# A change to a kernel

A Trainium2 kernel in raw Bass. Each change is traced through the code before it is run; then its result is given, and at the end why.

## The inputs

From the reference program:

~~~python
D_MODEL = 1024
BATCH = 1
SEQ = 256
DEPTH = 2
EPS = 1e-6
ROPE_THETA = 10000.0
NEG_INF = -1e30
D_FF = 2816
N_BRANCH = 3
MIX_WIDTH = 512
MLA_HEADS = 8
MLA_Q_RANK = 256
MLA_KV_RANK = 128
MLA_NOPE = 64
MLA_ROPE = 32
MLA_V = 64
MLA_QK = MLA_NOPE + MLA_ROPE
ATTN_BLOCK_Q = 128
GDN_HEADS = 4
GDN_DK = 128
GDN_DV = 128
GDN_CONV = 4
GDN_CHUNK = 64
MOBA_HEADS = 8
MOBA_DH = 64
MOBA_BLOCK = 256
MOBA_TOPK = 3
MOBA_QCHUNK = 64
IN_SPLITS = (
    MLA_Q_RANK,
    MLA_KV_RANK,
    MLA_ROPE,
    GDN_HEADS * GDN_DK,
    GDN_HEADS * GDN_DK,
    GDN_HEADS * GDN_DV,
    GDN_HEADS,
    GDN_HEADS,
    GDN_HEADS * GDN_DV,
    3 * MOBA_HEADS * MOBA_DH,
    N_BRANCH * D_MODEL,
)
D_IN = sum(IN_SPLITS)
SC_GROUPS = 8
SC_WIDTH = 512
SC_WIDTH_CONV = 3
CF_GROUPS = 8
CF_WIDTH = 512
CF_WIDTH_CONV = 31
EV_IN = 3 * SC_WIDTH + 2 * CF_WIDTH
EV_OUT_IN = SC_WIDTH + CF_WIDTH
LRU_HEADS = 8
LRU_WIDTH = 512
LRU_BLOCK = LRU_WIDTH // LRU_HEADS
LRU_CONV = 4
LRU_C = 8.0
def setup_inputs(seed=0):
    out = dict(first_inputs(seed))
    for name, value in second_inputs(seed + 1).items():
        if name != "x":
            out[name + "_2"] = value
    return out
def setup_inputs(seed=0):
    import zlib
    import numpy as np
    out = dict(_drawn_inputs(seed))
    spreads = {}
    factors = {'ffa_norm': 2.938,
     'mla_cq_norm': 8.0,
     'mla_ckv_norm': 8.0,
     'mla_q_norm': 8.0,
     'mla_k_norm': 8.0,
     'gdn_out_norm': 4.845,
     'moba_q_norm': 8.0,
     'moba_k_norm': 8.0,
     'ffb_norm': 3.761,
     'ev_cf_conv_b_2': 20.542,
     'ev_cf_ln_g_2': 21.388,
     'ev_cf_ln_b_2': 64.0,
     'od_lru_conv_b_2': 200.0,
     'od_lru_ba_2': 200.0,
     'od_lru_bx_2': 200.0,
     'od_q_norm_g_2': 143.672,
     'od_k_norm_g_2': 154.743,
     'ffn_conv_b_2': 64.0,
     'mix_norm_g_2': 2.86,
     'ffn_norm_g_2': 8.0,
     'od_lru_wa_2': 47.504,
     'od_lru_wx_2': 29.104,
     'od_lru_lam_2': 48.304,
     'od_lru_conv_w_2': 8.0}
    for name, (base, spread) in spreads.items():
        noise = np.random.default_rng([zlib.crc32(name.encode()), seed]).standard_normal(out[name].shape)
        drawn = base * np.exp(spread * noise) if base else spread * noise
        out[name] = jnp.asarray(drawn.astype(out[name].dtype))
    for name, factor in factors.items():
        out[name] = (out[name] * factor).astype(out[name].dtype)
    return out
~~~

## The kernel

This version passes the check below. Parts that the changes do not touch are left out, as marked.

~~~python
from contextlib import ExitStack
import numpy as np
import concourse.bass as bass
from concourse import mybir
F32 = mybir.dt.float32
F32R = mybir.dt.float32r
ACT = mybir.ActivationFunctionType
ALU = mybir.AluOpType
AX = mybir.AxisListType
PART = 128
TOK = 256
TT = TOK // PART
# ... lines 13 to 22 left out
AHEAD = SLOTS - 1
# ... lines 24 to 40 left out
DIL_BANK = (6, 2, 0, 6, 6)
# ... lines 42 to 48 left out
def plan():
# ... lines 50 to 72 left out
    run("od_out", 6)
# ... lines 74 to 78 left out
def order():
# ... lines 80 to 83 left out
    def group(key, count, first=0):
        return [AT[key] + first + i for i in range(count)]
# ... lines 86 to 95 left out
        take(("z", l), group(("z", l), 4))
        gates = group(("gates_a", l), 8) + group(("gates_b", l), 8) + group(("gates_c", l), 8)
        take(("gates", l), gates[:EARLY_GATES])
        take(("up", l), [AT["up", l] + 2, AT["up", l], AT["up", l] + 1])
        take(("late_gates", l), gates[EARLY_GATES:])
        for n, name in ((1, "branch_gdn"), (2, "branch_moba"), (0, "branch_mla")):
            take((name, l), [AT["branch", l] + 3 * dp + n for dp in range(4)])
        take(("out", l), group(("out", l), 8))
        ffn(("ffb", l))
    for key, count in (("ev_in", 20), ("ev_out", 8)):
        take(key, group(key, count))
    ffn(("ffn", 0))
    take("lru_in", group("lru_in", 8))
    take("dil_in", [u for g in DIL_ORDER for u in group("dil_in", 4 if g < 4 else 2, 4 * g)])
    take("od_out", group("od_out", 6))
# ... lines 111 to 117 stand in the diff
    at, n = {}, 0
    for name, width in items:
        at[name] = (n, n + width)
        n += width
    return at, n
HALVED, N_HALVED = columns(
    [(("gconv", l), 48) for l in range(DEPTH)] + [(("gout", l), 1) for l in range(DEPTH)]
    + [("cfconv", 4 * CFK), ("lng", 4), ("lnb", 4), ("lru_ba", 4), ("lru_bx", 4)]
    + [(("fconv", i), 4 * FT) for i in range(DEPTH)])
WHOLE, N_WHOLE = columns(
    [((n, l), 8) for n in ("ffa", "mix", "ffb", "mix2", "ffn2") for l in range(DEPTH)]
    + [(("cgain", l), 3) for l in range(DEPTH)]
    + [((n, l), w) for n, w in (("mlaq", LD), ("mlak", LD), ("mobaq", MD), ("mobak", MD), ("alog", GH), ("dtb", GH))
       for l in range(DEPTH)]
    + [("scconv", 12), ("cfbias", 4), ("lruconv", 16), ("lrubias", 4), ("lam", 4), ("dilq", DD), ("dilk", DD)])
# ... lines 133 to 179 left out
    def sig(self, l, step):
        self.done += 1
        assert self.at(l, step)[1] == self.done, (l, step)
        return self.sem, 1
# ... lines 184 to 195 left out
DVE2_STEPS = ["cen0", "cen1", "lnvar", "lndiag", "ysc_lo0", "ysc_lo1", "yb0", "yb1", "o2_0", "o2_1", "o2_lo0", "o2_lo1", "lamz", "dg", "xc", "sp4", "xin", "gin", "dgcol", "m2", "dvark", "dk", "dvarq", "ylru", "ylru_lo"]
ACT2_STEPS = ["cf0", "cf1", "lnsq0", "lnsq1", "ysc_hi0", "ysc_hi1", "lnth0", "lnth1", "o2_hi0", "o2_hi1", "spe", "lgsq", "rth", "ith", "a", "tq", "gth", "mult", "ksq", "qsq", "kT", "qT", "ylru_hi"]
POOL2_STEPS = ["lnrs", "drsk", "drsq"]
def build(nc, stream, params, consts, late_in, x_in, out):
    with ExitStack() as ctx:
# ... lines 201 to 219 left out
        ps = ctx.enter_context(nc.psum_tensor("ps", [PART, 8, 512], F32))
# ... lines 221 to 225 left out
        hi_ready, split_ready, unit_used = sem("hi_ready"), sem("split_ready"), sem("unit_used")
# ... lines 227 to 248 left out
        PE, DV, AC, PO = pe_ev[0], dve_ev[0], act_ev[0], pool_ev[0]
        PE2, DV2 = Events(sem("pe_step2"), PE2_STEPS), Events(sem("dve_step2"), DVE2_STEPS)
# ... lines 251 to 259 left out
        d_ptps, d_pt, d_o, d_hi, d_lo = sem("d_ptps"), sem("d_pt"), sem("d_o"), sem("d_hi"), sem("d_lo")
# ... lines 261 to 281 left out
        def bank(b, lo=0, hi=512):
# ... lines 283 to 292 left out
        def flat(ap):
            return ap.rearrange("p a b -> p (a b)")
# ... lines 295 to 324 left out
        tmpf = flat(tmp[:, :, :])
# ... lines 326 to 383 left out
        thr, thi, aa = gr(2200, 4, TOK), gr(3224, 4, TOK), gr(4248, 4, TOK)
        tqb, gin = tmp[:, 0:4, :], tmp[:, 4:8, :]
        block = ctx.enter_context(nc.Block())
        @block.sync
        def _(sp):
# ... lines 389 to 394 left out
            def load(u):
                sp.wait_ge(split_ready, u - RAW + 1)
                j = u - POS["od_out"]
                if 0 <= j < 4:
                    lo = AT["od_out"]
# ... lines 400 to 437 left out
        def _(act):
# ... lines 439 to 443 left out
            def split(u, j=0):
                if u >= UNITS:
                    return
                act.wait_ge(raw_loaded[u % RAW], 16 * (u // RAW + 1 + 2 * j))
                if u >= SLOTS:
                    act.wait_ge(unit_used, u - SLOTS + 1 + 6 * j)
                nc.scalar.activation(w_hi[:, u % SLOTS, :], raw[:, u % RAW, :], ACT.Copy).then_inc(hi_ready, 1)
            def token_squares(t, scratch):
                act.wait_ge(x_ready, 4 * t)
                for j in range(TT):
                    nc.scalar.activation(flat(scratch[:, 4 * j:4 * j + 4, :]), x[:, j, :], ACT.Square, accum_out=sc[:, j:j + 1]).then_inc(sq_ready, 1)
# ... lines 455 to 468 left out
            def ffn_norm(t, gain):
# ... lines 470 to 490 left out
                if t == NORMS - 1:
                    token_squares(t, gates)
                    for b in range(4):
                        act.wait_ge(h_ready, 8 * t + 2 * b + 2)
                        nc.scalar.activation(flat(tmp[:, 2 * b:2 * b + 2, :]), bank(TURN[b]), ACT.Copy).then_inc(xg_copied, 1)
# ... lines 496 to 500 left out
            def low_half(p, u_end, j=0):
                act.wait_ge(unit_used, u_end + 6 * j)
                nc.scalar.activation(glo, ps[:, 4 + 2 * p:6 + 2 * p, TOK:512], ACT.Copy).then_inc(lo_copied, 1)
            def gu_high(F, p, used, j=0):
                act.wait_ge(gu_ready, F + 1 + 2 * j)
                if used:
                    act.wait_ge(unit_used, used + 6 * j)
# ... lines 508 to 554 left out
            def gate_tile(l, i):
                act.wait_ge(unit_used, gate_at(l, i) + 1)
# ... lines 557 to 571 left out
            def o_high(g, chunk):
                act.wait_ge(o_ready, g + 1)
                nc.scalar.activation(a_hi[:, chunk, :], bank(4 + g % 2, 0, TOK), ACT.Copy).then_inc(o_hi, 1)
            def attention(l, kind, chunk, scale, rs=None):
                n0 = 8 * l + 4 * kind
                for j in range(4):
# ... lines 578 to 590 left out
                    o_high(n0 + j, chunk + j)
# ... lines 592 to 595 left out
            def mixer(l):
# ... lines 597 to 599 left out
                act.wait_ge(unit_used, POS["small", l] + 4)
# ... lines 601 to 613 left out
                act.wait_ge(unit_used, POS["moba_q", l] + 4)
# ... lines 615 to 620 left out
                for p in range(6):
                    u = POS["gdn", l] + 2 * p
                    split(u + AHEAD); split(u + 1 + AHEAD)
                    act.wait_ge(unit_used, u + 2)
# ... lines 625 to 643 left out
                def moba_copy(g):
                    act.wait_ge(unit_used, POS["moba", l] + 4 * g)
# ... lines 646 to 658 left out
                nc.scalar.activation(flat(tmp[:, :, :]), flat(y[:, 0:8, :]), ACT.Square).then_inc(*AC.sig(l, "gsq"))
# ... lines 660 to 672 left out
                def z_tile(q):
                    act.wait_ge(unit_used, POS["z", l] + 2 * q + 2)
                    nc.scalar.activation(flat(zs[:, 2 * q:2 * q + 2, :]), bank(6 + q), ACT.Tanh, scale=0.5).then_inc(z_th, 1)
# ... lines 676 to 678 left out
                for m in range(1, LEVELS):
# ... lines 680 to 684 left out
                    if m == 1:
# ... lines 686 to 688 left out
                        nc.scalar.activation(sA, flat(mqkv[:, 0:2, :]), ACT.Square)
                        nc.scalar.activation(sB, flat(mqkv[:, 2:4, :]), ACT.Square).then_inc(*AC.sig(l, "mobasq"))
# ... lines 691 to 704 left out
                nc.scalar.activation(flat(kTm), ps[:, 2:4, :], ACT.Copy)
# ... lines 706 to 711 left out
                nc.scalar.activation(flat(qTm), ps[:, 0:2, :], ACT.Copy).then_inc(*AC.sig(l, "mobaT"))
# ... lines 713 to 724 left out
                act.wait_ge(unit_used, u + 1)
                nc.scalar.activation(ksq, ps[:, 0:2, :], ACT.Square).then_inc(*AC.sig(l, "ksq"))
                split(u + 1 + AHEAD)
                act.wait_ge(unit_used, u + 2)
# ... lines 729 to 731 left out
                act.wait_ge(unit_used, u + 3)
                nc.scalar.activation(qv[:, :, 512:768], bank(7).rearrange("p (j n) -> p j n", j=TT), ACT.Copy).then_inc(*AC.sig(l, "qcopy"))
                act.wait_ge(*AC.at(l, "qcopy"))
                nc.scalar.activation(qsq, flat(ql), ACT.Square).then_inc(*AC.sig(l, "qsq"))
# ... lines 736 to 773 left out
            def even():
# ... lines 775 to 803 left out
                for p in range(2):
                    act.wait_ge(*DV2.at(0, f"cen{p}"))
                    nc.scalar.activation(flat(tmp[:, 2 * p:2 * p + 2, :]), flat(cf[:, 2 * p:2 * p + 2, :]), ACT.Square
# ... lines 807 to 816 left out
                for p in range(2):
                    act.wait_ge(*DV2.at(0, f"yb{p}"))
                    nc.scalar.activation(flat(lnth[:, 2 * p:2 * p + 2, :]), flat(cf[:, 2 * p:2 * p + 2, :]), ACT.Tanh
                                         ).then_inc(*AC2.sig(0, f"lnth{p}"))
                split(e0 + 2 + AHEAD)
                for p in range(2):
                    act.wait_ge(*DV2.at(0, f"o2_{p}"))
                    nc.scalar.activation(a_hi[:, 12 + 2 * p:14 + 2 * p, :], o2[:, 4 + 2 * p:6 + 2 * p, :], ACT.Copy
                                         ).then_inc(*AC2.sig(0, f"o2_hi{p}"))
                for k in range(3, 8):
                    split(e0 + k + AHEAD)
            def odd():
                n0 = POS["lru_in"]
                split(n0 - 1 + AHEAD)
                for q in range(4):
                    split(n0 + 2 * q + AHEAD); split(n0 + 2 * q + 1 + AHEAD)
                act.wait_ge(*DV2.at(0, "lamz"))
                link(nc.scalar.activation(sc[:, 288:292], sc[:, 284:288], ACT.Abs))
                nc.scalar.activation(sc[:, 292:296], sc[:, 288:292], ACT.Exp, scale=-1.0).then_inc(*AC2.sig(0, "spe"))
                act.wait_ge(lru_copy, 4)
                nc.scalar.activation(gin, lg, ACT.Square).then_inc(*AC2.sig(0, "lgsq"))
                d0 = POS["dil_in"]
                def dil_split(*units):
                    for i in units:
# ... lines 841 to 848 stand in the diff
                    e.then_inc(dil_copy, 1)
                def squares(i, copied):
                    act.wait_ge(dil_copy, copied)
                    nc.scalar.activation(dsq[i], dil[i], ACT.Square).then_inc(*AC2.sig(0, i + "sq"))
                for o, b, bias, step in ((thr, 2, "lru_ba", "r"), (thi, 4, "lru_bx", "i")):
                    act.wait_ge(*PE2.at(0, step))
                    for i in range(4):
                        q = nc.scalar.activation(o[:, i, :], bank(b + i // 2, (i % 2) * TOK, (i % 2 + 1) * TOK), ACT.Tanh,
                                                 scale=0.5, bias=half(bias, i))
                    q.then_inc(*AC2.sig(0, step + "th"))
                dil_split(0)
                act.wait_ge(*DV2.at(0, "sp4"))
                act.wait_ge(*AC2.at(0, "rth"))
                for i in range(4):
                    k = sc[:, 296 + i:297 + i]
                    q = nc.scalar.activation(aa[:, i, :], thr[:, i, :], ACT.Exp, scale=k, bias=k)
                q.then_inc(*AC2.sig(0, "a"))
                dil_split(1)
                for i in range(4):
                    k = sc[:, 296 + i:297 + i]
                    q = nc.scalar.activation(tqb[:, i, :], thr[:, i, :], ACT.Tanh, scale=k, bias=k)
                q.then_inc(*AC2.sig(0, "tq"))
                dil_split(2)
                act.wait_ge(*DV2.at(0, "gin"))
                nc.scalar.activation(gin, gin, ACT.Tanh, scale=0.7978845608028654).then_inc(*AC2.sig(0, "gth"))
                dil_split(3)
                dil_evac(0)
                act.wait_ge(*DV2.at(0, "m2"))
                nc.scalar.activation(thr, thr, ACT.Sqrt).then_inc(*AC2.sig(0, "mult"))
                dil_split(4, 5, 6, 7)
                dil_evac(1)
                squares("k", 2)
                dil_split(8, 9, 10, 11)
                dil_evac(2)
                squares("q", 3)
                act.wait_ge(*PE2.at(0, "kT"))
                nc.scalar.activation(flat(kTd), ps[:, 3:6, :], ACT.Copy, scale=dgain).then_inc(*AC2.sig(0, "kT"))
                act.wait_ge(*PE2.at(0, "qT"))
                nc.scalar.activation(flat(qTd), ps[:, 0:3, :], ACT.Copy).then_inc(*AC2.sig(0, "qT"))
                dil_split(12)
                def d_exps(h):
                    p = h % 2
                    act.wait_ge(d_nmax, h + 1)
                    s = sc[:, 304 + 16 * p:320 + 16 * p]
                    for g in range(DG):
                        rs = [drs["q"][:, 12 * j + DH * g + h:12 * j + DH * g + h + 1] for j in range(TT)]
                        nc.scalar.activation(Pd[p][:, g, 0:128], bank(3 * p + g, 0, 128), ACT.Exp, bias=s[:, 0:1],
                                             scale=rs[0], accum_out=s[:, 2 + g:3 + g])
                        q = nc.scalar.activation(Pd[p][:, g, 128:384], bank(3 * p + g, 128, 384), ACT.Exp, bias=s[:, 1:2],
                                                 scale=rs[1], accum_out=s[:, 5 + g:6 + g])
# ... lines 899 to 928 stand in the diff
                nc.scalar.activation(PTd[h % 2], ps[:, 3 * (h % 2):3 * (h % 2) + 3, 0:384], ACT.Copy).then_inc(d_pt, 1)
            def d_high(pair):
                act.wait_ge(d_o, pair + 1)
                nc.scalar.activation(a_hi[:, 12 + pair, :], bank(6, TOK * pair, TOK * (pair + 1)), ACT.Copy).then_inc(d_hi, 1)
            t, F = 0, 0
            for l in range(DEPTH):
                ffn_norm(t, ("ffa", l)); t += 1
                ffn(POS["ffa", l], F); F += FT
                act.wait_ge(params_loaded, 32)
                mix_norm(l, t); t += 1
                mixer(l)
                ffn_norm(t, ("ffb", l)); t += 1
                if l:
                    lo, hi = HALVED["cfconv"]
# ... lines 943 to 954 left out
        def _(pool):
# ... lines 956 to 1001 left out
            for c in range(4):
                part = slice(n_taps // 4 * c, n_taps // 4 * (c + 1))
                nc.gpsimd.tensor_tensor(wtap[:, part, :], each(const("rows"), n_taps // 4), over(wcomp[:, part], TAP_ROWS), ALU.mult
                                        ).then_inc(taps_set, 1)
            norm(t); t += 1
            pool.wait_ge(*DV2.at(0, "lnvar"))
# ... lines 1008 to 1010 left out
            for i in "kq":
                pool.wait_ge(*DV2.at(0, f"dvar{i}"))
# ... lines 1013 to 1015 left out
        def _(dve):
# ... lines 1017 to 1022 left out
            def need(n):
                dve.wait_ge(dve_chain, n)
            def link(ins):
                need(tick(ins))
            V.memset(ones[:], 1.0).then_inc(consts_set, 1)
            def split(u, j=0):
                if u >= UNITS:
                    return
                dve.wait_ge(hi_ready, u + 1 + 6 * j)
                V.tensor_tensor(w_lo[:, u % SLOTS, :], raw[:, u % RAW, :], w_hi[:, u % SLOTS, :], ALU.subtract
                                ).then_inc(split_ready, 1)
            def update(t, units, factor, gain=None):
                for i in range(4):
                    if i < 3:
                        dve.wait_ge(bank_done, 3 * (t - 1) + i + 1)
                    else:
                        dve.wait_ge(unit_used, units)
# ... lines 1040 to 1043 left out
            def store(t, units):
                for c in range(KC):
                    if c < KC - 2:
                        dve.wait_ge(bank_done, 3 * (t - 1) + c // 2 + 1)
                    else:
                        dve.wait_ge(unit_used, units)
# ... lines 1050 to 1077 left out
            def scaled_narrow(p, u_end):
                dve.wait_ge(unit_used, u_end)
# ... lines 1080 to 1177 left out
            def rotate(v, heads, half_, tabs, m1, m2):
# ... lines 1179 to 1189 left out
                def sums(n, done=None):
                    need(n)
# ... lines 1192 to 1219 left out
            def o_low(g, chunk):
                dve.wait_ge(o_hi, g + 1)
                V.tensor_tensor(a_lo[:, chunk, :], bank(4 + g % 2, 0, TOK), a_hi[:, chunk, :], ALU.subtract
                                ).then_inc(o_split, 1)
            def merge(l, i):
                n, dp = (1, 2, 0)[i // 4], i % 4
                dve.wait_ge(unit_used, POS["branch_gdn", l] + i + 1)
                th = flat(gates[:, 8 * n + 2 * dp:8 * n + 2 * dp + 2, :])
# ... lines 1228 to 1237 left out
            def attention(l, kind, chunk, scale, rs=None):
# ... lines 1239 to 1241 left out
                for j in range(4):
                    first, (second,) = FILLS[kind][j]
                    if j < 3:
                        normalise(n0 + j)
                    if j or kind:
                        for f in first:
# ... lines 1248 to 1263 left out
                    if j:
                        o_low(n0 + j - 1, chunk + j - 1)
# ... lines 1266 to 1269 left out
                o_low(n0 + 3, chunk + 3)
# ... lines 1271 to 1276 left out
            def rope_tables(l, j):
# ... lines 1278 to 1285 left out
                need(n)
# ... lines 1287 to 1301 left out
            def mixer(l):
# ... lines 1303 to 1336 left out
                def conv(p):
# ... lines 1338 to 1341 left out
                    for k in range(GK - 1):
                        for q in range(2):
                            if k:
                                need(n[q])
# ... lines 1346 to 1371 left out
                def z_gate(q):
                    dve.wait_ge(z_th, 2 * l + q + 1)
                    v = flat(zs[:, 2 * q:2 * q + 2, :])
# ... lines 1375 to 1439 left out
                mq, mk = (flat(mqkv[:, 2 * q:2 * q + 2, :]).rearrange("p (a b) -> p a b", b=MD) for q in range(2))
# ... lines 1441 to 1464 left out
                for m in range(1, LEVELS):
                    dve.wait_ge(*(DV.at(l, "XT0") if m == 1 else DV.at(l, ("T", m - 1))))
                    pairs = lambda v: v.rearrange("p (a q s) -> p a q s", q=2, s=1 << m)
                    if m < LEVELS - 1:
                        dve.wait_ge(*PE.at(l, ("X", m)))
                        for e in range(2 if m < LEVELS - 2 else 1):
                            v = pairs(flat(X)[hrow[e], :])[:, :, 0, :]
# ... lines 1472 to 1478 left out
                    else:
                        for e in range(2):
                            if m < LEVELS - 2:
                                o = v = pairs(flat(XTh)[hrow[e], :])[:, :, 1, :]
# ... lines 1483 to 1527 left out
                for q in range(2):
                    i = V.scalar_tensor_tensor(flat(oz[:, 2 * q:2 * q + 2, :]), bank(4 + q), half(("gout", l)),
                                               flat(zs[:, 2 * q:2 * q + 2, :]), ALU.mult, ALU.mult)
# ... lines 1531 to 1538 left out
                link(V.tensor_reduce(ssk, flat(ksq).rearrange("p (a b) -> p a b", b=LN), AX.X, ALU.add))
# ... lines 1540 to 1546 left out
                need(n)
# ... lines 1548 to 1597 left out
            def even(t):
# ... lines 1599 to 1604 left out
                for i in range(4):
                    dve.wait_ge(unit_used, n0 + 2 * i + 2)
# ... lines 1607 to 1614 left out
                def short_in(i):
                    dve.wait_ge(unit_used, n0 + 10 + 2 * i)
# ... lines 1617 to 1623 left out
                def short_taps(q):
                    for k in range(SCK):
                        for i in (2 * q, 2 * q + 1):
# ... lines 1627 to 1630 left out
                            else:
                                need(n[i])
                                n[i] = tick(V.scalar_tensor_tensor(ysc[:, i, :], cx[:, i, k:k + TOK], w, ysc[:, i, :], ALU.mult, ALU.add))
                def short_scaled(q):
                    need(n[2 * q + 1])
                    n[2 * q] = n[2 * q + 1] = tick(V.tensor_tensor(ysc[:, 2 * q:2 * q + 2, :], ysc[:, 2 * q:2 * q + 2, :], each(er, 2), ALU.mult))
                def short_out(q):
                    dve.wait_ge(unit_used, b0 + 2 + 2 * q)
                    need(n[2 * q + 1])
                    V.tensor_tensor(flat(o2[:, 2 * q:2 * q + 2, :]), flat(ysc[:, 2 * q:2 * q + 2, :]), bank(6 + q), ALU.mult
                                    ).then_inc(b_read, 1)
                def short_low(q):
                    dve.wait_ge(*AC2.at(0, f"ysc_hi{q}"))
                    V.tensor_tensor(a_lo[:, 8 + 2 * q:10 + 2 * q, :], o2[:, 2 * q:2 * q + 2, :], a_hi[:, 8 + 2 * q:10 + 2 * q, :],
                                    ALU.subtract).then_inc(*DV2.sig(0, f"ysc_lo{q}"))
# ... lines 1646 to 1655 left out
                for i in range(4):
                    e = V.scalar_tensor_tensor(cf[:, i, :], bank(4, 0, TOK), -1.0 / 512, cf[:, i, :], ALU.mult, ALU.add)
                    if i % 2:
                        e.then_inc(*DV2.sig(0, f"cen{i // 2}"))
# ... lines 1660 to 1666 left out
                V.tensor_scalar(sc[:, 278:280], bank(5, 0, 2), 1.0 / 512, EPS, ALU.mult, ALU.add).then_inc(*DV2.sig(0, "lnvar"))
# ... lines 1668 to 1670 left out
                V.tensor_scalar(diag[:, 128:256], ident, sc[:, 277:278], None, ALU.mult).then_inc(*DV2.sig(0, "lndiag"))
# ... lines 1672 to 1677 left out
                for p in range(2):
                    for i in (2 * p, 2 * p + 1):
                        n[i] = tick(V.scalar_tensor_tensor(cf[:, i, :], cf[:, i, :], half("lng", i), bank(4, 0, TOK), ALU.mult, ALU.mult))
                    for i in (2 * p, 2 * p + 1):
                        need(n[i])
                        e = V.tensor_scalar(cf[:, i, :], cf[:, i, :], half("lnb", i), None, ALU.add)
                        if i % 2:
                            e.then_inc(*DV2.sig(0, f"yb{p}"))
# ... lines 1686 to 1689 left out
                for p in range(2):
                    dve.wait_ge(*AC2.at(0, f"lnth{p}"))
                    V.scalar_tensor_tensor(flat(o2[:, 4 + 2 * p:6 + 2 * p, :]), flat(lnth[:, 2 * p:2 * p + 2, :]), 1.0,
                                           flat(cf[:, 2 * p:2 * p + 2, :]), ALU.add, ALU.mult).then_inc(*DV2.sig(0, f"o2_{p}"))
                for p in range(2):
                    dve.wait_ge(*AC2.at(0, f"o2_hi{p}"))
                    V.tensor_tensor(a_lo[:, 12 + 2 * p:14 + 2 * p, :], o2[:, 4 + 2 * p:6 + 2 * p, :], a_hi[:, 12 + 2 * p:14 + 2 * p, :],
                                    ALU.subtract).then_inc(*DV2.sig(0, f"o2_lo{p}"))
                for k in range(2, 7):
                    split(POS["ev_out"] + k + AHEAD)
            def odd(t):
                n0 = POS["lru_in"]
                link(V.memset(lx[:, :, 0:LK - 1], 0.0))
                V.tensor_scalar(sc[:, 284:288], whole("lam", 0, 4), -1.0, None, ALU.mult).then_inc(*DV2.sig(0, "lamz"))
                token_factors(t, n0, orow, False)
                V.tensor_tensor(diag[:, 0:DD], whole("dilq", 0, DD), whole("dilk", 0, DD), ALU.mult)
                V.tensor_tensor(diag[:, DD:2 * DD], whole("dilq", 0, DD), whole("dilk", 0, DD), ALU.mult).then_inc(*DV2.sig(0, "dg"))
                n = [0] * 4
                for q in range(4):
                    dve.wait_ge(unit_used, n0 + 2 * q + 2)
# ... lines 1710 to 1713 left out
                    if q < 2:
                        dve.wait_ge(lru_copy, q + 1)
                        for k in range(LK):
                            for i in (2 * q, 2 * q + 1):
# ... lines 1718 to 1721 left out
                                need(n[i])
                                e = V.scalar_tensor_tensor(xc[:, i, :], lx[:, i, k:k + TOK], w, xc[:, i, :], ALU.mult, ALU.add)
                                if (k, i) == (LK - 1, 3):
                                    e.then_inc(*DV2.sig(0, "xc"))
                                else:
                                    n[i] = tick(e)
                d0 = POS["dil_in"]
# ... lines 1729 to 1732 left out
                V.tensor_scalar(sp, sp, -4.0, None, ALU.mult).then_inc(*DV2.sig(0, "sp4"))
                split(d0 + AHEAD)
                dve.wait_ge(*AC2.at(0, "ith"))
                V.scalar_tensor_tensor(flat(thi), flat(thi), 1.0, flat(xc), ALU.add, ALU.mult).then_inc(*DV2.sig(0, "xin"))
                dve.wait_ge(*AC2.at(0, "lgsq"))
                link(V.tensor_scalar(flat(gin), flat(gin), 0.044715, 1.0, ALU.mult, ALU.add))
                V.tensor_tensor(flat(gin), flat(gin), flat(lg), ALU.mult).then_inc(*DV2.sig(0, "gin"))
                split(d0 + 1 + AHEAD)
                dve.wait_ge(*PE2.at(0, "dgT"))
                V.tensor_copy(dgain, bank(1, 0, 1)).then_inc(*DV2.sig(0, "dgcol"))
                split(d0 + 2 + AHEAD)
                dve.wait_ge(*AC2.at(0, "tq"))
                link(V.tensor_tensor(flat(thr), flat(aa), flat(aa), ALU.mult))
                link(V.scalar_tensor_tensor(flat(tqb), flat(thr), 1.0, flat(tqb), ALU.add, ALU.mult))
                V.tensor_scalar(flat(thr), flat(tqb), -1.0, 2.0 ** -100, ALU.mult, ALU.max).then_inc(*DV2.sig(0, "m2"))
                split(d0 + 3 + AHEAD)
                dve.wait_ge(*AC2.at(0, "gth"))
                tick(V.scalar_tensor_tensor(flat(gin), flat(gin), 1.0, flat(lg), ALU.add, ALU.mult))
                for i in range(4, 8):
                    split(d0 + i + AHEAD)
                def variances(i):
                    dve.wait_ge(*AC2.at(0, i + "sq"))
                    link(V.tensor_reduce(dss[i], flat(dsq[i]).rearrange("p (a b) -> p a b", b=DD), AX.X, ALU.add))
                    V.tensor_scalar(dss[i], dss[i], 1.0 / DD, EPS, ALU.mult, ALU.add).then_inc(*DV2.sig(0, f"dvar{i}"))
                variances("k")
                split(d0 + 8 + AHEAD)
                dve.wait_ge(*AC2.at(0, "mult"))
                link(V.scalar_tensor_tensor(flat(tqb), flat(tqb), -2.0 ** -100, flat(thr), ALU.is_le, ALU.mult))
                dve.wait_ge(*DV2.at(0, "xin"))
                link(V.scalar_tensor_tensor(flat(thi), flat(thi), 0.5, flat(tqb), ALU.mult, ALU.mult))
                for i in range(4):
                    scan = tick(V.tensor_tensor_scan(tqb[:, i, :], aa[:, i, :], thi[:, i, :], 0.0, ALU.mult, ALU.add))
# ... lines 1765 to 1768 left out
                e.then_inc(*DV2.sig(0, "dk"))
                split(d0 + 9 + AHEAD)
                variances("q")
                for i in range(10, 13):
                    split(d0 + i + AHEAD)
# ... lines 1774 to 1789 left out
                def dnorm(h):
                    p = h % 2
                    dve.wait_ge(d_exp, h + 1)
                    s, rec = sc[:, 304 + 16 * p:320 + 16 * p], sc[:, 312 + 16 * p:316 + 16 * p]
                    link(V.tensor_reduce(rec[:, 0:2], s[:, 2:8].rearrange("p (a b) -> p a b", b=3), AX.X, ALU.add))
                    link(V.reciprocal(rec[:, 2:4], rec[:, 0:2]))
                    tick(V.tensor_scalar(Pd[p][:, :, 0:128], Pd[p][:, :, 0:128], rec[:, 2:3], None, ALU.mult))
                    V.tensor_scalar(Pd[p][:, :, 128:384], Pd[p][:, :, 128:384], rec[:, 3:4], None, ALU.mult).then_inc(d_p, 1)
                def part(j):
                    dve.wait_ge(unit_used, POS["od_out"] + j + 1)
                    for q in range(TT):
                        v = x[:, q, TOK * j:TOK * (j + 1)]
                        e = V.tensor_tensor(v, bank(7, q * TOK, (q + 1) * TOK), v, ALU.add)
                        if q:
                            e.then_inc(part_read, 1)
                        else:
                            tick(e)
# ... lines 1807 to 1840 stand in the diff
                V.tensor_tensor(a_lo[:, 12 + pair, :], bank(6, TOK * pair, TOK * (pair + 1)), a_hi[:, 12 + pair, :], ALU.subtract).then_inc(d_lo, 1)
            split(0)
            for c in range(KC):
                gained_low(0, c, ("ffa", 0))
            split(1)
            split(2)
            square_sums()
            for u in range(3, AHEAD):
                split(u)
            dve.wait_ge(consts_loaded, 16)
            t, F = 0, 0
            for l in range(DEPTH):
                t += 1
                ffn(POS["ffa", l], F, t - 1); F += FT
                if l == 0:
# ... lines 1856 to 1865 left out
            for i, (mix, end) in enumerate(((even, POS["ev_out"] + 8), (odd, POS["od_out"] + 6))):
# ... lines 1867 to 1875 left out
        def _(pe):
# ... lines 1877 to 1909 left out
            def fm(u, o, j=0, t=None, middle=None, ks=range(KC)):
# ... lines 1911 to 1921 left out
                if KC - 1 in ks:
                    i.then_inc(unit_used, 1)
            def fm_wide(u, b, j=0):
                for q in range(2):
                    s = (u + q) % SLOTS
                    pe.wait_ge(split_ready, u + q + 1 + 6 * j)
                    for k in range(KC):
                        w = slice(k * 128, (k + 1) * 128)
                        mm(bank(b + q), w_hi[:, s, w], flat(a_both[:, k, :, :]), start=(k == 0), stop=False)
                for q in range(2):
# ... lines 1932 to 1935 left out
                    i.then_inc(unit_used, 1)
            def fm_pair(u, b, t):
# ... lines 1938 to 1947 left out
                for k in range(KC):
                    w = slice(k * 128, (k + 1) * 128)
                    pe.wait_ge(h_ready, 8 * t + k + 1)
                    for q in range(2):
                        i = mm(o[q], w_hi[:, s[q], w], a_lo[:, k, :], start=False, stop=(k == KC - 1), skip_group_check=True)
                        if k == KC - 1:
                            i.then_inc(unit_used, 1)
            def km(u, chunk, first, last, j=0):
                s = u % SLOTS
                pe.wait_ge(split_ready, u + 1 + 6 * j)
                for n in range(KC):
                    o = bank(n // 2, (n % 2) * TOK, (n % 2 + 1) * TOK)
                    w = slice(n * 128, (n + 1) * 128)
                    mm(o, w_hi[:, s, w], a_hi[:, chunk, :], start=(first and n % 2 == 0), stop=False, skip_group_check=True)
                    mm(o, w_hi[:, s, w], a_lo[:, chunk, :], start=False, stop=False, skip_group_check=True)
                    i = mm(o, w_lo[:, s, w], a_hi[:, chunk, :], start=False, stop=last, skip_group_check=True)
                    if last and n % 2 and n < KC - 1:
                        i.then_inc(bank_done, 1)
                i.then_inc(unit_used, 1)
            def km_tokens(u, chunk, first, last, j=0):
                s = u % SLOTS
                pe.wait_ge(split_ready, u + 1 + 6 * j)
                for n in range(2):
                    w = slice(512 * n, 512 * n + 512)
                    for tt in range(TT):
                        o, tk = bank(TT * n + tt), slice(128 * tt, 128 * tt + 128)
                        mm(o, a_hi[:, chunk, tk], w_hi[:, s, w], start=first, stop=False)
                        mm(o, a_hi[:, chunk, tk], w_lo[:, s, w], start=False, stop=False)
                        i = mm(o, a_lo[:, chunk, tk], w_hi[:, s, w], start=False, stop=last)
                        if last and (n, tt) != (1, TT - 1):
                            i.then_inc(bank_done, 1)
                i.then_inc(unit_used, 1)
            def tm(u, b, cols, kts, k0, first, last, t=None, c0=0, raw_of=None, middle=None):
                s = u % SLOTS
                pe.wait_ge(split_ready, u + 1)
                step = UC // kts
                for i in range(kts):
                    k = k0 + i
                    if t is not None:
                        pe.wait_ge(h_ready, 8 * t + k + 1)
                    if raw_of is not None:
                        pe.wait_ge(xg_ready, 8 * raw_of + k + 1)
                    if middle and i:
                        middle()
                    w = slice(i * step, i * step + cols)
                    for j in range(TT):
                        o = bank(b + j, 0, cols)
                        tk = slice(128 * j, 128 * j + 128)
                        st, sp_ = first and i == 0, last and i == kts - 1
                        mm(o, a_hi[:, c0 + k, tk], w_hi[:, s, w], start=st, stop=False)
                        mm(o, a_hi[:, c0 + k, tk], w_lo[:, s, w], start=False, stop=False)
                        q = mm(o, a_lo[:, c0 + k, tk], w_hi[:, s, w], start=False, stop=sp_)
                q.then_inc(unit_used, 1)
            def ffn(n0, F0, t):
# ... lines 2002 to 2009 left out
                def down(f, u, first, last, j=0):
                    pe.wait_ge(gu_split, F0 + f + 1 + 2 * j)
                    (km if t == NORMS - 1 else km_tokens)(u, 8 + f % 2, first, last, j)
# ... lines 2013 to 2049 left out
            def branch_unit(l, i):
# ... lines 2051 to 2064 left out
                q.then_inc(unit_used, 1)
# ... lines 2066 to 2070 left out
            def attention(l, kind, q, k, v, lead):
                n0 = 8 * l + 4 * kind
                def scores(j):
                    g = n0 + j
                    if g:
                        pe.wait_ge(exp_done, g)
                    for e in range(2):
                        mm(bank(e, 0, 128), q(2 * j + e)[:, 0:128], k(2 * j + e)[:, 0:128])
                    for e in range(2):
                        i = mm(bank(e, 128, 384), q(2 * j + e)[:, 128:256], k(2 * j + e))
                    i.then_inc(scores_ready, 1)
# ... lines 2082 to 2101 left out
                scores(0)
                for step in lead:
                    step()
                for j in range(4):
                    for f in FILLS[kind][j][0]:
                        fill(l, f)
                    if j < 3:
                        if kind and j == 1:
                            pe.wait_ge(*AC.at(l, "kT1"))
                        scores(j + 1)
# ... lines 2112 to 2116 left out
            def mixer(l, t):
                ev = lambda s, st: pe.wait_ge(*s.at(l, st))
                turn_x(t, MIX_TURN)
                for i in range(4):
                    tm(POS["small", l] + i, 0, SMALL, 2, 2 * i, i == 0, i == 3, c0=12, raw_of=l)
                for i in range(4):
                    tm(POS["moba_q", l] + i, 4, 512, 2, 2 * i, i == 0, i == 3, c0=12, middle=None if i else lambda: mix_spread(l, t))
# ... lines 2124 to 2148 left out
                def moba(g, i, middle=None):
                    tm(POS["moba", l] + 4 * (g - 1) + i, 4, 512, 2, 2 * i, i == 0, i == 3, middle=middle)
# ... lines 2151 to 2282 left out
                i.then_inc(unit_used, 1)
                pe.wait_ge(o_split, 8 * l + 4)
                tm(u + 1, 4, 512, 2, 0, True, True, c0=8)
# ... lines 2286 to 2295 left out
                i.then_inc(unit_used, 1)
# ... lines 2297 to 2318 left out
                for k in range(KC):
                    pe.wait_ge(mix_split, 4 * l + k // 2 + 1)
                    km_tokens(POS["out", l] + k, k, k == 0, k == KC - 1)
            def even(t):
# ... lines 2323 to 2368 left out
                pe.wait_ge(*DV2.at(0, "lndiag"))
                mm(bank(4, 0, TOK), ones[:], diag[:]).then_inc(*PE2.sig(0, "lnbc"))
                pe.wait_ge(pair_read, 8)
                pe.wait_ge(*DV2.at(0, "ysc_lo0"))
                km_tokens(POS["ev_out"], 8, True, False)
                km_tokens(POS["ev_out"] + 1, 9, False, False)
                pe.wait_ge(*DV2.at(0, "ysc_lo1"))
                km_tokens(POS["ev_out"] + 2, 10, False, False)
                km_tokens(POS["ev_out"] + 3, 11, False, False)
                for k in range(4, 8):
                    pe.wait_ge(*DV2.at(0, f"o2_lo{(k - 4) // 2}"))
                    km_tokens(POS["ev_out"] + k, 8 + k, False, k == 7)
            def odd(t):
                n0 = POS["lru_in"]
                turn_x(t, TURN)
                fm_pair(n0, OD_BANK[0], t)
                for i in range(2, 8):
                    fm(n0 + i, bank(OD_BANK[i // 2], (i % 2) * TOK, (i % 2 + 1) * TOK),
# ... lines 2387 to 2398 stand in the diff
                    lo = LATE[name][0]
                    for i in range(4):
                        e = mm(bank(b + i // 2, (i % 2) * TOK, (i % 2 + 1) * TOK), late[:, lo + 128 * i:lo + 128 * i + 128], xc[:, i, :])
                    e.then_inc(*PE2.sig(0, step))
                pe.wait_ge(*DV2.at(0, "dg"))
                nc.tensor.transpose(bank(1, 0, 128), diag[:, 0:128], ident).then_inc(*PE2.sig(0, "dgT"))
                pe.wait_ge(lru_copy, 3)
                dil_units(0)
                pe.wait_ge(lru_copy, 4)
                pe.wait_ge(*AC2.at(0, "rth"))
                dil_units(1)
                pe.wait_ge(*DV2.at(0, "dgcol"))
                dil_units(2)
                pe.wait_ge(dil_copy, 1)
                dil_units(3, 0, 1)
# ... lines 2414 to 2420 left out
                pe.wait_ge(*DV2.at(0, "dk"))
# ... lines 2422 to 2426 left out
                dil_units(3, 1, 1)
                pe.wait_ge(*AC2.at(0, "qT"))
                def scores(pair):
                    if pair:
                        pe.wait_ge(d_pt, 2)
                    for g in range(DG):
                        for n, r in enumerate(hrow):
                            mm(bank(3 * n + g, 0, 128), qTd[r, 2 * g + pair, 0:128], kTd[r, 2 * g + pair, 0:128])
                        for n, r in enumerate(hrow):
                            e = mm(bank(3 * n + g, 128, 384), qTd[r, 2 * g + pair, 128:256], kTd[r, 2 * g + pair, :])
                            if g == DG - 1:
                                e.then_inc(d_scores, 1)
# ... lines 2439 to 2445 left out
                def pv(pair):
                    pe.wait_ge(d_pt, 2 * pair + 2)
# ... lines 2448 to 2456 left out
                                   skip_group_check=True)
                    e.then_inc(d_o, 1)
                def part(j):
                    u = POS["od_out"] + j
                    if j:
                        pe.wait_ge(part_read, j)
                    s = u % SLOTS
                    pe.wait_ge(split_ready, u + 1)
                    for tt in range(TT):
                        o, tk = bank(7, tt * TOK, (tt + 1) * TOK), slice(128 * tt, 128 * tt + 128)
                        for k in range(4):
                            w = slice(k * 256, k * 256 + 256)
                            mm(o, a_hi[:, 8 + k, tk], w_hi[:, s, w], start=(k == 0), stop=False)
                            mm(o, a_hi[:, 8 + k, tk], w_lo[:, s, w], start=False, stop=False)
# ... lines 2471 to 2495 stand in the diff
            for l in range(DEPTH):
                ffn(POS["ffa", l], F, t); F += FT; t += 1
                mixer(l, t); t += 1
                ffn(POS["ffb", l], F, t); F += FT; t += 1
            for i, mix in enumerate((even, odd)):
                mix(t); t += 1
                ffn(POS["ffn", i], F, t); F += FT; t += 1
def kernel(**inputs):
    import concourse.bacc as bacc
    from concourse.bass_utils import run_bass_kernel_spmd as run
    a = {k: np.asarray(v) for k, v in inputs.items()}
    stream = np.zeros((UNITS, PART, UC), np.float32)
    def fm(u, w):
        n = w.shape[1] // 128
        stream[u:u + n] = w.reshape(8, 128, n, 128).transpose(2, 1, 0, 3).reshape(n, 128, UC)
    def tm(u, w, kts=2):
        n, c = w.shape[0] // (128 * kts), w.shape[1]
        stream[u:u + n].reshape(n, 128, kts, UC // kts)[:, :, :, :c] = w.reshape(n, kts, 128, c).transpose(0, 2, 1, 3)
# ... lines 2514 to 2522 left out
    for l in range(DEPTH):
# ... lines 2524 to 2528 left out
        tm(AT["small", l], np.concatenate([cq, ckv, kr, gb, ga], 1))
        fm(AT["gdn", l], np.concatenate([gq, gk, gv], 1))
        fm(AT["z", l], gz)
        for i in range(3):
            tm(AT["moba", l] + 4 * i, m[:, 512 * i:512 * i + 512])
# ... lines 2534 to 2536 left out
        tm(AT["up", l], uq[:, :512])
        tm(AT["up", l] + 1, uq[:, 512:])
# ... lines 2539 to 2550 left out
    for i in range(4):
        tm(AT["dil_in"] + 4 * i, od[:, 1024 + 512 * i:1536 + 512 * i])
    tm(AT["dil_in"] + 16, od[:, 3072:], 4)
    km(AT["od_out"], a["od_w_out_2"][0])
# ... lines 2555 to 2599 left out
~~~

## The check

Each version is built for the chip and then run in the instruction-level simulator with its race detector on. The run must end, and the outputs must be finite and agree with the reference within bounds. A version can fail by a data race, a semaphore race, a deadlock, NaN or inf, wrong values, a read of memory that it has not written, or a refusal by the build. The simulator fills memory that was never written with NaN and refuses most reads of bytes that still belong to an earlier tile. The race detector takes semaphore waits and drains, with what follows from them, as order. Queue order serves between TensorE's matmuls and transposes, except in the row-tile case below; on another engine it does not order a compute instruction's write after an earlier compute instruction's read, whatever the distance. It also counts as data races, when nothing orders them, two engines on one PSUM bank and 32-partition quadrant, reads included; two matmuls from different row tiles of one tiling mode into one bank and quadrant; and two Pool instructions in which different Q7 cores both read or both write the same 16 partitions, the cores being counted from each operand's start partition. A wait on an engine's compute instruction covers its earlier compute instructions. Most reads of SBUF or PSUM bytes last written under another tensor's name are refused, padding included.

## Change 1, to the kernel above

~~~diff
--- before.py
+++ after.py
@@ -111,7 +111,8 @@
     ffn(("ffn", 1))
     return seq, pos
 EARLY_GATES = 18
-DIL_ORDER = (2, 1, 0, 3, 4)
+DIL_ORDER = (2, 1, 0, 4, 3)
+DIL_AT = (0, 4, 8, 12, 14)
 STREAM, POS = order()
 NORMS = 5 * DEPTH
 def columns(items):
@@ -841,8 +842,9 @@
                         split(d0 + i + AHEAD)
                 act.wait_ge(rs_ready, NORMS - 1)
                 def dil_evac(i):
-                    g, n = DIL_ORDER[i], 4 if i < 4 else 2
-                    act.wait_ge(unit_used, d0 + 4 * i + n)
+                    g = DIL_ORDER[i]
+                    n = 4 if g < 4 else 2
+                    act.wait_ge(unit_used, d0 + DIL_AT[i] + n)
                     b, w = DIL_BANK[i], 128 * n
                     for j in range(TT):
                         e = nc.scalar.activation(qkv[:, j, 512 * g:512 * g + w], bank(b + j, 0, w), ACT.Copy, scale=sc[:, 4 + j:5 + j])
@@ -899,30 +901,30 @@
                     q.then_inc(d_exp, 1)
                 def od_split(k):
                     split(POS["od_out"] + k + AHEAD)
+                dil_evac(3)
                 dil_split(13)
                 d_exps(0)
-                dil_evac(3)
+                dil_split(14)
                 d_exps(1)
-                dil_split(14)
+                dil_split(15)
                 d_turned(0)
                 act.wait_ge(*DV2.at(0, "ylru"))
                 nc.scalar.activation(a_hi[:, 8:12, :], thi, ACT.Copy).then_inc(*AC2.sig(0, "ylru_hi"))
+                dil_split(16)
+                dil_evac(4)
                 d_turned(1)
-                dil_split(15)
-                dil_evac(4)
-                dil_split(16)
+                dil_split(17)
+                od_split(0)
                 d_exps(2)
                 d_high(0)
+                od_split(1)
                 d_exps(3)
                 d_turned(2)
-                dil_split(17)
-                od_split(0)
+                od_split(2)
                 d_turned(3)
-                od_split(1)
-                od_split(2)
                 od_split(3)
+                od_split(4)
                 d_high(1)
-                od_split(4)
                 od_split(5)
             def d_turned(h):
                 act.wait_ge(d_ptps, h + 1)
@@ -1807,34 +1809,34 @@
                 def od_split(k):
                     split(POS["od_out"] + k + AHEAD)
                 dve.wait_ge(late_loaded, 16)
+                need(scan)
+                V.scalar_tensor_tensor(flat(thi), flat(gin), 0.5, flat(tqb), ALU.mult, ALU.mult).then_inc(*DV2.sig(0, "ylru"))
                 dmax(0)
+                split(d0 + 13 + AHEAD)
                 dmax(1)
                 dnorm(0)
-                split(d0 + 13 + AHEAD)
-                need(scan)
-                V.scalar_tensor_tensor(flat(thi), flat(gin), 0.5, flat(tqb), ALU.mult, ALU.mult).then_inc(*DV2.sig(0, "ylru"))
+                split(d0 + 14 + AHEAD)
                 dnorm(1)
-                split(d0 + 14 + AHEAD)
+                split(d0 + 15 + AHEAD)
                 dve.wait_ge(*AC2.at(0, "ylru_hi"))
                 V.tensor_tensor(a_lo[:, 8:12, :], thi, a_hi[:, 8:12, :], ALU.subtract).then_inc(*DV2.sig(0, "ylru_lo"))
-                split(d0 + 15 + AHEAD)
+                split(d0 + 16 + AHEAD)
+                split(d0 + 17 + AHEAD)
+                part(0)
                 dmax(2)
-                part(0)
+                od_split(0)
                 dmax(3)
+                part(1)
+                dnorm(2)
                 d_low(0)
-                dnorm(2)
-                split(d0 + 16 + AHEAD)
-                part(1)
+                od_split(1)
                 dnorm(3)
-                split(d0 + 17 + AHEAD)
                 part(2)
-                od_split(0)
-                od_split(1)
+                od_split(2)
                 part(3)
-                od_split(2)
-                d_low(1)
                 od_split(3)
                 od_split(4)
+                d_low(1)
                 dve.wait_ge(part_read, 4)
             def d_low(pair):
                 dve.wait_ge(d_hi, pair + 1)
@@ -2387,12 +2389,12 @@
                        middle=(lambda: ffn_spread(t)) if i == 3 else None)
                 d0 = POS["dil_in"]
                 def dil_units(i, first=0, count=4):
-                    b = DIL_BANK[i]
+                    b, u = DIL_BANK[i], d0 + DIL_AT[i]
                     for n in range(first, first + count):
-                        if i < 4:
-                            tm(d0 + 4 * i + n, b, 512, 2, 2 * n, n == 0, n == 3)
+                        if DIL_ORDER[i] < 4:
+                            tm(u + n, b, 512, 2, 2 * n, n == 0, n == 3)
                         else:
-                            tm(d0 + 16 + n, b, 256, 4, 4 * n, n == 0, n == 1)
+                            tm(u + n, b, 256, 4, 4 * n, n == 0, n == 1)
                 pe.wait_ge(*DV2.at(0, "xc"))
                 pe.wait_ge(late_loaded, 16)
                 for name, b, step in (("wa", 2, "r"), ("wx", 4, "i")):
@@ -2471,25 +2473,24 @@
                             e = mm(o, a_lo[:, 8 + k, tk], w_hi[:, s, w], start=False, stop=(k == 3))
                     e.then_inc(unit_used, 1)
                 scores(0)
-                dil_units(3, 2, 2)
                 pe.wait_ge(dil_copy, 4)
-                dil_units(4, 0, 1)
+                dil_units(4, 0, 3)
                 turn(0)
+                dil_units(4, 3, 1)
                 turn(1)
-                dil_units(4, 1, 1)
-                scores(1)
                 pe.wait_ge(*DV2.at(0, "ylru_lo"))
                 pe.wait_ge(dil_copy, 5)
                 part(0)
+                scores(1)
+                part(1)
                 pv(0)
-                part(1)
+                part(2)
                 turn(2)
-                part(2)
+                part(3)
                 turn(3)
                 pe.wait_ge(d_lo, 1)
-                part(3)
+                km_tokens(POS["od_out"] + 4, 12, True, False)
                 pv(1)
-                km_tokens(POS["od_out"] + 4, 12, True, False)
                 pe.wait_ge(d_lo, 2)
                 km_tokens(POS["od_out"] + 5, 13, False, True)
             t, F = 0, 0
~~~

### Trace

1. Hunks in order.
- `DIL_ORDER` becomes (2,1,0,4,3) and `DIL_AT` is new; the stream order of dil_in changes.
- `dil_evac`: width from `g`, wait on `unit_used`, banks `DIL_BANK[i]`, writes `qkv`.
- ACT sequence: `dil_evac(3)` moves before `dil_split(13)`; later splits, evacuation 4 and `d_high(1)` are re-placed.
- DVE sequence: ylru moves before `dmax(0)`; splits, `part`s and `d_low`s are re-placed.
- `dil_units`: positions from `DIL_AT`, tile kind from `DIL_ORDER[i]`.
- PE sequence: the last dil units are split 3+1, `scores(1)` goes after `part(0)`, `km_tokens(POS["od_out"] + 4, 12, True, False)` goes before `pv(1)`; banks 0 to 7, semaphores `d_pt`, `d_lo`, `dil_copy`.

2. Does the new stream order match the indices? `order()` takes 4 units for g<4 and 2 for g=4, so the starts are 0, 4, 8, 12 and 14, equal to `DIL_AT`. The name is used only inside functions that run later. The host packs by `AT["dil_in"]`, which is unaffected. For i=3 (g=4), the retained `dil_units(3, 0, 1)` and `dil_units(3, 1, 1)` give n=0 and n=1 with `tm(u + n, b, 256, 4, 4 * n, n == 0, n == 1)`, so k runs 0 to 7. For i=4 (g=3), n=0..2 and then 3 use u=d0+14..d0+17 with width 512. Unit 17 is last, and POS od_out = d0+18 (called o0). Consistent.

3. `dil_evac(3)`: g=4, n=2, wait `unit_used` d0+14, banks 6 and 7, columns 0:256 into `qkv` 2048:2304. `dil_evac(4)`: wait d0+18, columns 512 into 1536:2048. PE's `pe.wait_ge(dil_copy, 4)` stands before `dil_units(4, 0, 3)` reuses banks 6 and 7, and `dil_copy` 5 stands before `part(0)` in bank 7 and the later `pv(0)`, whose bank 6 is read by `d_high`. That wait also puts both late column groups before `pv(0)`.

4. Can the early evacuation hang? ACT reaches `dil_evac(3)` after kT, qT and `dil_split(12)`. PE issues unit 13 before its wait on qT, and its split is `AHEAD` units earlier. `split(d0+i+AHEAD)` waits `unit_used` d0+i, because AHEAD = SLOTS-1. Nothing there depends on ACT work behind the evacuation.

5. ylru moved up. It reads `gin` and `tqb` and writes `thi`; `need(scan)` moves with it and covers the scans' reads of `thi` and the earlier tick on `gin`. ACT's copy waits `ylru`, and ylru_lo waits `ylru_hi`. The part of `dmax` that might use other buffers is left out.

6. The interleaving, walked for deadlock.
- First trip: PE `scores(0)`, DVE `dmax(0)`, split 13 (hi from ACT before `d_exps(0)`), `dmax(1)`; ACT `d_exps(0)`, split 14 (d0+14 met), `d_exps(1)`, split 15 needing unit d0+14 used. PE issues 14, 15, 16 after `dil_copy` 4, so this is met.
- Middle: DVE `dnorm(0)`, split 14, `dnorm(1)` give `d_p` 2; PE `turn(0)`, unit 17, `turn(1)`. ACT `d_turned(0)`, ylru_hi, split 16, `dil_evac(4)` at d0+18, `d_turned(1)`, split 17, `od_split(0)` at d0+18. DVE ylru_lo follows ylru_hi, then splits 16 and 17. PE `part(0)` and then `scores(1)` with `d_pt` 2. DVE `part(0)`, `dmax(2)`, `od_split(0)`, `dmax(3)`, `part(1)`.
- Last: ACT `d_exps(2)`, `d_high(0)` after `pv(0)`; DVE `dnorm(2)`, `d_low(0)`, `od_split(1)`, `dnorm(3)`. PE `part(2)`, `turn(2)`, `part(3)`, `turn(3)`, km, `pv(1)`. ACT `d_high(1)` needs `d_o` 2, and DVE `d_low(1)` follows. No cycle among the printed waits.

7. The swap at the end of PE: does anything hold the out-projection off banks that ACT still reads? `km_tokens` writes `bank(TT * n + tt)`: n=0 gives banks 0 and 1, n=1 gives banks 2 and 3, each 512 columns wide, with `start=first` true for unit o0+4. ACT's `d_turned(h)` copies `ps[:, 3 * (h % 2):3 * (h % 2) + 3, 0:384]`: h=2 reads banks 0, 1 and 2, h=3 reads banks 3, 4 and 5. Formerly `pv(1)` stood first, and its `pe.wait_ge(d_pt, 2 * pair + 2)` = 4 meant both copies were done. Now that wait comes after the km.

8. Which waits remain before the km? `pe.wait_ge(d_lo, 1)`, and inside it `split_ready` >= o0+5.
- `d_lo` 1 comes from `d_low(0)`, which DVE issues before `dnorm(3)`; it needs `d_hi` 1, from ACT's `d_high(0)`, ahead of `d_exps(3)`, `d_turned(2)` and `d_turned(3)`. It orders neither copy.
- `split_ready` o0+5 means the split of unit o0+4. ACT issues units o0+3+AHEAD and up only after `d_turned(3)`. The printed `range(3, AHEAD)` prologue, after `split(0)` to `split(2)`, puts unit o0+4 among the splits ahead of `d_turned(3)` for any AHEAD of 2 or more; the number behind `AHEAD` is left out.
- `turn(3)` sits before the km on PE. Its copy needs `d_ptps` 4, so `d_turned(3)` cannot even begin before `turn(3)` has finished, and the km follows `turn(3)` immediately with both remaining waits already met. No hidden wait inside `turn(3)` can cover a copy that starts after it.

9. Consequence: the km's n=1, tt=1 matmuls write bank 3 on all partitions while ACT reads bank 3 for `PTd[1]`. This is a PE write against an ACT read with no order. The Trainium skill's PSUM page says two engines on one bank and quadrant at once collide, without arbitration, and that semaphores must guard by bank. Banks 0 to 2 against `d_turned(2)` likewise have no printed order, though the middle of `turn` is left out. If the km wins, `PTd` also takes wrong values, but the detector meets the unordered pair first.

10. Remaining places. `pv(1)` in bank 6 comes after `d_lo` 1, past the reads of pair 0. `part(j)` on bank 7 waits `part_read` j. The km's reads of `a_hi`/`a_lo` chunk 12 are covered by `d_lo` 1. `scores(1)` over banks 0 to 5 waits `d_pt` 2. These close.

11. Weighing: no build fault and no cycle shows in the printed lines. The lost `d_pt` 4 ahead of the km is certain on every schedule, as bank 3 has no ordering path. The forecast is a data race between the unit o0+4 matmuls and ACT's `d_turned(3)` copy.

Verdict before the run: it fails with a data race (chance of passing: 4 in 100).

### Result

The version failed with a data race.

~~~text
PsumBankConflict: PSUM bank conflict (core 0): PE WRITE(ps) and the earlier Activation READ(ps) both use PSUM bank 0, partitions 0-31, and nothing orders them: the earlier instruction is Activation instruction #1439 and engine PE is only synchronized with Activation instructions through #1438.
Prior Instruction I-3135 : ACT Activation wait:S[d_ptps]>=3 out=[dt.float32@arena_set+10000:[[13184, 128], [1, 1152]]] in=[dt.float32@ps_set:[[4096, 128], [512, 3], [1, 384]], 0, 1, 0] func=ActivationFunctionType.Copy  update:S[d_pt]++1
Current Instruction I-15176 :  PE Matmult wait:S[split_ready]>=547 out=[dt.float32@ps_set:[[4096, 128], [1, 512]]] in=[dt.float32r@w_hi_set:[[6144, 128], [1, 512]], dt.float32r@a_both_set+6144:[[10240, 128], [1, 128]]] start_tensor_calc=True stop_tensor_calc=False tile_size=(128, 128) tile_position=(0, 0) 
~~~

## Trying a fix

Steps 7 to 9 found this fault. The message's `d_ptps` >= 3 marks `d_turned(2)`, Activation #1439, reading banks 0 to 2; the matmul into bank 0, waiting `split_ready` >= 547, is the km of unit o0+4. PE is synchronized only through #1438. A `d_pt` 4 wait covers both this copy and `d_turned(3)`.

~~~diff
--- before.py
+++ after.py
@@ -2490,4 +2490,5 @@
                 turn(3)
                 pe.wait_ge(d_lo, 1)
+                pe.wait_ge(d_pt, 4)
                 km_tokens(POS["od_out"] + 4, 12, True, False)
                 pv(1)
~~~

Waiting for `d_pt` 4 puts both copies before the first write to banks 0 to 3, and the km still precedes `pv(1)`. `d_turned(3)` needs `turn(3)` and `od_split(2)`, whose `unit_used` count comes from `part(1)`, so no cycle arises. `pv(1)` later repeats a wait already met. The run got as far as this km without another fault, so the remaining risk is one hidden in the tail, such as `d_high(1)` or the next splits. Chance of passing: 93 in 100.

The patched version passed the check.

The run passed, which bears out that the missing `d_pt` order was the fault and that nothing behind the km failed this check; the patched version was not run on a chip. The patch cures the race, with more order than needed: banks 0 to 2 need only `d_pt` 3, and only bank 3 needs `d_pt` 4. So the km's matmuls into banks 0 to 2 can no longer overlap `d_turned(3)`'s copy. The km still precedes `pv(1)`, but it now waits for the same count that `pv(1)` waits for. The try's claim of no cycle rests partly on the lines of `turn` that are left out; the patched run ended, which settles it.

## Why change 1 failed

The deciding rule is on the Trainium skill's PSUM page: different engines on one bank and quadrant must be ordered by semaphore. Before the change `pv(1)` stood first, and its wait `2 * pair + 2` = 4 covered both copies; the wait in `pv(0)` reaches only 2. The page says the hardware does not arbitrate and colliding reads mostly return wrong data, so a run on a chip could give wrong results; that was not tried.

The trace in hindsight. Steps 7 and 8 held and decided the case. Step 11 forecast a race with "ACT's `d_turned(3)` copy"; the reported pair is `d_turned(2)` on bank 0, the first bank that the km writes, while bank 3 is the last. Step 9 noted banks 0 to 2 but left them open because the middle of `turn` is left out; the message settles that nothing there orders them. The bank 3 pair was never reported by a run, and the patched version orders it by `d_pt` 4.

Step 8 left `AHEAD` open; the message's `w_hi` pitch of 6144 gives 6 slots of 1024 columns, so `AHEAD` is 5.

To carry over. When a matmul group moves ahead of another on PE, list the semaphore waits inside the group it overtakes. For each bank and quadrant that it writes, check that every earlier read or write by another engine that those waits had ordered is still ordered by some wait.
